# A change to a kernel

A Trainium2 kernel in raw Bass. Each change is traced through the code before it is run; then its result is given, and at the end why.

## The inputs

From the reference program:

~~~python
D_MODEL = 1024
BATCH = 1
SEQ = 256
DEPTH = 1
D_CONV = D_MODEL
CONV_WIDTH = 31
N_HEADS = 8
HEAD_DIM = 64
V_DIM = 2 * HEAD_DIM
ROT_DIM = HEAD_DIM // 4
ROPE_THETA = 500000.0
Q_BLOCK = 128
QK_W = N_HEADS * 2 * HEAD_DIM
V_W = N_HEADS * V_DIM
N_EXPERTS = 32
TOP_K = 4
D_FF = D_MODEL
SWIGLU_ALPHA = 1.702
SWIGLU_LIMIT = 7.0
EPS = 1e-6
IN_COLS = 2 * D_CONV + 2 * QK_W + V_W + 2 * D_MODEL
kernel_name = 'hybrid_conformer_diffattn_moe_block'
_drawn_inputs = setup_inputs
def setup_inputs(seed: int = 0) -> dict:
    key = jax.random.key(seed)
    ks = jax.random.split(key, 32)
    f32 = jnp.float32
    L = DEPTH
    def nrm(k, shape, scale):
        return jax.random.normal(k, shape, f32) * scale
    return {
        'x': nrm(ks[0], (BATCH, SEQ, D_MODEL), 1.0),
        'c': nrm(ks[1], (BATCH, D_MODEL), 1.0),
        'positions': (jnp.arange(SEQ, dtype=jnp.int32)[None, :]
                      + jax.random.randint(ks[2], (BATCH, 1), 0, 1024, dtype=jnp.int32)),
        'w_ada': nrm(ks[3], (L, D_MODEL, 6 * D_MODEL), 0.5 * D_MODEL ** -0.5),
        'b_ada': nrm(ks[4], (L, 6 * D_MODEL), 0.02),
        'norm1_g': 1.0 + nrm(ks[5], (L, D_MODEL), 0.1),
        'w_in': nrm(ks[6], (L, D_MODEL, IN_COLS), D_MODEL ** -0.5),
        'conv_w': nrm(ks[7], (L, CONV_WIDTH, D_CONV), CONV_WIDTH ** -0.5),
        'conv_b': nrm(ks[8], (L, D_CONV), 0.02),
        'conv_ln_g': 1.0 + nrm(ks[9], (L, D_CONV), 0.1),
        'conv_ln_b': nrm(ks[10], (L, D_CONV), 0.02),
        'w_conv_out': nrm(ks[11], (L, D_CONV, D_MODEL), D_CONV ** -0.5),
        'b_conv_out': nrm(ks[12], (L, D_MODEL), 0.02),
        'q_norm_g': 1.0 + nrm(ks[13], (L, HEAD_DIM), 0.1),
        'k_norm_g': 1.0 + nrm(ks[14], (L, HEAD_DIM), 0.1),
        'lambda_q1': nrm(ks[15], (L, HEAD_DIM), 0.1),
        'lambda_k1': nrm(ks[16], (L, HEAD_DIM), 0.1),
        'lambda_q2': nrm(ks[17], (L, HEAD_DIM), 0.1),
        'lambda_k2': nrm(ks[18], (L, HEAD_DIM), 0.1),
        'subln_g': 1.0 + nrm(ks[19], (L, V_DIM), 0.1),
        'w_attn_out': nrm(ks[20], (L, V_W, D_MODEL), V_W ** -0.5),
        'b_gate': nrm(ks[21], (L, 2 * D_MODEL), 0.02),
        'w_o': nrm(ks[22], (L, D_MODEL, D_MODEL), D_MODEL ** -0.5),
        'norm2_g': 1.0 + nrm(ks[23], (L, D_MODEL), 0.1),
        'w_router': nrm(ks[24], (L, D_MODEL, N_EXPERTS), D_MODEL ** -0.5),
        'b_router': nrm(ks[25], (L, N_EXPERTS), 0.01),
        'w_up': nrm(ks[26], (L, N_EXPERTS, D_MODEL, 2 * D_FF), D_MODEL ** -0.5),
        'b_up': nrm(ks[27], (L, N_EXPERTS, 2 * D_FF), 0.02),
        'w_down': nrm(ks[28], (L, N_EXPERTS, D_FF, D_MODEL), D_FF ** -0.5),
        'b_down': nrm(ks[29], (L, N_EXPERTS, D_MODEL), 0.02),
    }
def setup_inputs(seed=0):
    import zlib
    import numpy as np
    out = dict(_drawn_inputs(seed))
    spreads = {}
    factors = {'conv_b': 6.231,
     'conv_ln_g': 3.539,
     'conv_ln_b': 8.0,
     'b_conv_out': 6.887,
     'q_norm_g': 4.637,
     'k_norm_g': 5.349,
     'lambda_q1': 6.327,
     'lambda_k1': 8.0,
     'lambda_q2': 6.476,
     'lambda_k2': 8.0,
     'subln_g': 2.964,
     'b_gate': 8.0,
     'b_router': 4.571,
     'b_up': 8.0,
     'b_down': 8.0}
    for name, (base, spread) in spreads.items():
        noise = np.random.default_rng([zlib.crc32(name.encode()), seed]).standard_normal(out[name].shape)
        drawn = base * np.exp(spread * noise) if base else spread * noise
        out[name] = __import__('jax').numpy.asarray(drawn.astype(out[name].dtype))
    for name, factor in factors.items():
        out[name] = (out[name] * factor).astype(out[name].dtype)
    return out
~~~

## The kernel

This version passes the check below. Parts that the changes do not touch are left out, as marked.

~~~python
import math
from contextlib import ExitStack
import concourse.bass as bass
from concourse import mybir
F32 = mybir.dt.float32
BF16 = mybir.dt.bfloat16
I32 = mybir.dt.int32
U32 = mybir.dt.uint32
ALU = mybir.AluOpType
ACT = mybir.ActivationFunctionType
AX = mybir.AxisListType.X
P = 128
T = 256
TT = T // P
D = 1024
KD = D // P
NB = 512
HEADS = 8
HD = 64
# ... lines 20 to 27 left out
SLOTS = 32
# ... lines 29 to 41 left out
GATE_SLOT, VALUE_SLOT, HEAD_SLOT, CONV_SLOT, SMALL_SLOT, ROW_SLOT = 6, 7, 8, 9, 10, 11
# ... lines 43 to 54 left out
def build(nc, x, c, positions, w_ada, b_ada, norm1_g, w_in, conv_w, conv_b, conv_ln_g, conv_ln_b,
# ... lines 56 to 58 left out
    with ctx:
        def sb(name, shape, dt=F32):
            return ctx.enter_context(nc.sbuf_tensor(name, shape, dt))
        def sem(name):
            return ctx.enter_context(nc.semaphore(name))
# ... lines 64 to 68 left out
        u_conv = sb("u_conv", [P, KD, PAD + T])
# ... lines 70 to 92 left out
        oT = buf_c[:, :, :].rearrange("p a b -> p (a b)").rearrange("p (k t) -> p k t", k=KD)
# ... lines 94 to 139 left out
        gate1 = area_k[:, 592:592 + D]
# ... lines 141 to 152 left out
        modrow2 = slot(ROW_SLOT, 0, 2 * NB).rearrange("p (a n) -> p a n", a=2)
# ... lines 154 to 158 left out
        ones = small([P, P])
# ... lines 160 to 202 left out
        PS = [ctx.enter_context(nc.psum_tensor(f"bank{i}", [P, NB], F32)) for i in range(8)]
        UP, GX, DOWN, TR = PS[0], PS[1], PS[2], PS[3]
        Y = PS[4:8]
        blk_full = [sem(f"blk_full{i}") for i in range(RING)]
        w_full = [sem(f"w_full{i}") for i in range(NSLOT)]
        chunk_used = [sem(f"chunk{j}_used") for j in range(CHUNKS)]
        in_c, in_x, in_rows, in_cols, in_taps, in_small, in_bias, in_moe, in_rows2 = (
            sem(n) for n in ("in_c", "in_x", "in_rows", "in_cols", "in_taps", "in_small", "in_bias", "in_moe", "in_rows2"))
        in_eb = [sem(f"in_eb{i}") for i in range(3)]
        made = sem("constants_made")
        zeroed = sem("bias_rows_zeroed")
        c_ready, xT_done = (sem(n) for n in ("c_ready", "xT_done"))
        place_ready, ends_ready, r0_ready, r0_sum = (sem(n) for n in ("place_ready", "ends_ready", "r0_ready", "r0_sum"))
        conv_in = [sem(f"conv_rows{i}_in") for i in range(4)]
        row_done, row_kept, col_done, mod1_ready, vec_done, quarter_done, lo_full, lo_free = (
            sem(n) for n in ("row_done", "row_kept", "col_done", "mod1_ready", "vec_done", "quarter_done",
                             "lo_full", "lo_free"))
        xn_ready, h1T_low, h1T_high = (sem(n) for n in ("xn_ready", "h1T_low", "h1T_high"))
        bank_full = [sem(f"bank_full{i}") for i in range(4)]
        bank_free = [sem(f"bank_free{i}") for i in range(4)]
        glu_sig, qk_ready, rope_ready, rope_arg = (sem(n) for n in ("glu_sig", "qk_ready", "rope_ready", "rope_arg"))
        qk_sum, qk_rms, qk_rec = sem("qk_sum"), sem("qk_rms"), sem("qk_rec")
        act_step, dve_step, x_ssq = sem("act_step"), sem("dve_step"), sem("x_ssq")
        sc_full, s_max, exp_done, pa_ready, o_ready = (
            sem(n) for n in ("sc_full", "s_max", "exp_done", "pa_ready", "o_ready"))
        on_ready, lam_arg = (
            sem(n) for n in ("on_ready", "lam_arg"))
        conv_done, csq_ready, ln_ready, sw_sig, sw_lin, swish_ready = (
            sem(n) for n in ("conv_done", "csq_ready", "ln_ready", "sw_sig", "sw_lin", "swish_ready"))
        gate_ready, mixed, h_sq, h_rms, ws_ready, b2_done, pos0_ready = (
            sem(n) for n in ("gate_ready", "mixed", "h_sq", "h_rms", "ws_ready", "b2_done", "pos0_ready"))
        lg_ready, tw_ready, routed_ready, comb_ready, m_ready, oh_ready, units_ready = (
            sem(n) for n in ("lg_ready", "tw_ready", "routed_ready", "comb_ready", "m_ready",
                             "oh_ready", "units_ready"))
# ... lines 237 to 242 stand in the diff
            sem(n) for n in ("glu_ready", "sg_ready", "act_ready", "t_done", "actT_ready", "oe_ready", "combined"))
        UP_DONE, DOWN_DONE = chunk_used[3], chunk_used[5]
        out_left, out_right, stored, u_step = sem("out_left"), sem("out_right"), sem("stored"), sem("u_step")
        def block_of(w, col):
            return w[0, :, col:col + NB].rearrange("(k p) n -> p k n", p=P)
        def ada_block(col, i):
            return w_ada[0, :, col:col + 4 * NB].rearrange("(p k) n -> p k n", k=KD)[:, 2 * i:2 * i + 2, :]
# ... lines 250 to 254 left out
        ADA0 = [0, 0]
        QK0 = len(blocks)
        blocks += [block_of(w_in, NB * i) for i in range(4, 8)]
        V0 = len(blocks)
        blocks += [block_of(w_in, NB * i) for i in range(8, 10)]
        GATE0 = len(blocks)
        blocks += [block_of(w_in, NB * i) for i in range(10, 14)]
        ADA0[1] = len(blocks)
        blocks += [ada_block(8 * NB, i) for i in range(4)]
        COUT0 = len(blocks)
        blocks += [block_of(w_conv_out, 0), block_of(w_conv_out, NB)]
        AOUT0 = len(blocks)
        blocks += [block_of(w_attn_out, 0), block_of(w_attn_out, NB)]
        ADA0[0] = len(blocks)
        blocks += [ada_block(4 * NB, i) for i in range(4)]
        WO0 = len(blocks)
# ... lines 271 to 274 left out
        def blk(n, k=KD):
            return W[:, place(n) * BLOCKF:(place(n) + 1) * BLOCKF].rearrange("p (k n) -> p k n", k=k)
# ... lines 277 to 284 left out
        used = {}
        def used_by(n, use):
            used[n] = (bank_full[use % 4], use // 4 + 1)
# ... lines 288 to 299 left out
        order = [("conv", i) for i in range(4, 8)]
        order += [("qk", i) for i in range(8)]
        order += [("v", i) for i in range(4)] + [("qkT", i) for i in range(8)]
        for h in range(HEADS):
            if h >= 2:
                order += [("o", h - 2)]
            order += [("gate", h)]
            if h:
                order += [("aT", h - 1)]
            if h == MEAN_AT:
                order += [("mean", 0)]
# ... lines 311 to 320 stand in the diff
        CONV_USE = use_of["conv", 4] - 4
# ... lines 322 to 333 stand in the diff
        units_bank, units_full = PS[END_USE % 4], sem("units_full")
        assert GA_USE % 4 == 1
        MEAN_USE, VAR_USE = use_of["mean", 0], use_of["var", 0]
        def gate_use(h):
            return use_of["gate", h]
        def aT_use(h):
            return use_of["aT", h]
        def o_use(h):
            return use_of["o", h]
        for i in range(4):
            used[FIRST_ADA[i]] = (row_done, i + 1)
        for i in range(2):
            used[FIRST_CONV[i]] = ((quarter_done, 2), (lo_full, 4))[i]
        for i in range(3):
            for gi in range(2):
# ... lines 349 to 363 stand in the diff
            return PS[4 + k] if k < 4 else bank(CONV_USE + k)
        def full(eng, use):
            eng.wait_ge(bank_full[use % 4], use // 4 + 1)
        def freed(eng, use):
            eng.wait_ge(bank_free[use % 4], use // 4 + 1)
        def fill(pe, use):
            if use >= 4:
                pe.wait_ge(bank_free[use % 4], use // 4)
# ... lines 372 to 375 left out
        def _(sp):
            sp.dma_start(cT[:], c.rearrange("b (p k) -> p (b k)", k=KD)).then_inc(in_c, 16)
            sp.dma_start(x_tok[:], x[0].rearrange("(t p) d -> p t d", p=P)).then_inc(in_x, 16)
            for i in range(4):
                for m in range(2):
                    n, dst, src = first_ada(i, m)
                    sp.dma_start(dst, src).then_inc(blk_full[place(n)], 16)
                if i == 0:
                    sp.wait_ge(zeroed, 1)
                    for m in range(2):
                        rows = b_ada[0, D * m:D * m + D].rearrange("(i j c) -> j i c", i=4, j=2)
                        dst = ada_bias[64 * m:64 * m + 64:32, 0, :].rearrange("j (i c) -> j i c", i=4)
                        sp.dma_start(dst, rows).then_inc(in_rows, 16)
                for h in range(2):
                    src = w_in[0, T * i:T * i + T, D * h:D * h + NB].rearrange("(k p) n -> p k n", p=P)
                    sp.dma_start(first_conv(i)[:, :, h, :], src).then_inc(conv_in[i], 16)
            def load_chunk(e, j):
# ... lines 393 to 395 left out
                else:
                    src = w_down[0, e, NB * (j - 4):NB * (j - 4) + NB, :].rearrange("(p r) n -> p (r n)", r=4)
                    dst = wslot(e, j)
                if (e, j) == (EXPERTS - 1, CHUNKS - 1):
                    sp.dma_start(dst[:, 0:2 * D], src[:, 0:2 * D]).then_inc(w_full[chunk_slot(e, j)], 16)
                    sp.dma_start(dst[:, 2 * D:4 * D], src[:, 2 * D:4 * D]).then_inc(last_rows, 16)
                else:
                    sp.dma_start(dst, src).then_inc(w_full[chunk_slot(e, j)], 16)
            def load_bias(piece):
                src = b_up[0, :, D * piece:D * piece + D] if piece < 2 else b_down[0]
                for q in range(3):
                    sp.dma_start(ebias_in[piece][32 * q:32 * q + 32, :], src).then_inc(in_eb[piece], 16)
            for n, src in enumerate(blocks):
                if n < RING:
                    continue
                if n == ADA0[1] + 1:
                    for piece in range(3):
                        load_bias(piece)
# ... lines 414 to 425 stand in the diff
                dst = blk(n, src.shape[1])
                for half in range(parts_of(n)):
                    pair = parts_of(n) == 2
                    sp.dma_start(dst[:, :, T * half:T * half + T] if pair else dst,
                                 src[:, :, half, :] if pair else src).then_inc(blk_full[place(n)], 16)
            sp.wait_ge(*used[ADA0[0] + 2])
            load_chunk(0, 4)
            full(sp, YA_USE + 3)
            load_chunk(0, 5)
            sp.wait_ge(mixed, 4)
            load_chunk(1, 0)
            sp.wait_ge(*used[ADA0[0] + 3])
# ... lines 438 to 446 stand in the diff
            load_chunk(1, 4)
            full(sp, RK_USE)
            sp.wait_ge(comb_ready, 1)
            load_chunk(1, 5)
            sp.wait_ge(ends_ready, 1)
            for e in range(EXPERTS - AHEAD):
                end = sp.value_load(unit_ends[0:1, e:e + 1], min_val=e + 1, max_val=UCOLS - 1)
                for j in range(CHUNKS):
                    sp.wait_ge(chunk_used[j], end)
                    load_chunk(e + AHEAD, j)
            for q in (0, 1):
                sp.wait_ge(out_left, q + 1)
                sp.dma_start(out_quarter(q), x_tok[:, :, T * q:T * q + T]).then_inc(stored, 16)
            sp.wait_ge(stored, 16 * 2 * TT)
        @block.gpsimd
        def _(pool):
            g = nc.gpsimd
            n = 0
            def step(ins):
                nonlocal n
                n += 1
                ins.then_inc(made, 1)
                pool.wait_ge(made, n)
# ... lines 470 to 502 left out
            def part(ins, sem_, n):
                ins.then_inc(sem_, 1)
                pool.wait_ge(sem_, n)
            def parts(dst, src, sem_, n):
                part(g.tensor_copy(dst[0:96, :], src[0:96, :]), sem_, n + 1)
                part(g.tensor_tensor(src[0:96, :], src[0:96, :], dst[0:96, :], ALU.subtract), sem_, n + 2)
                for q in (1, 2):
                    rows = slice(32 * q, 32 * q + 32)
                    part(g.tensor_copy(dst[rows, :], src[rows, :]), sem_, n + 2 + q)
                part(g.tensor_tensor(dst[64:96, :], src[64:96, :], dst[64:96, :], ALU.subtract), sem_, n + PARTS)
            for k in range(KD):
                pool.wait_ge(sw_sig, k + 1)
                g.tensor_scalar(conv_acc[:, k, :], conv_acc[:, k, :], cols[:, 8 + k:9 + k], cols[:, 16 + k:17 + k],
                                ALU.mult, ALU.add).then_inc(sw_lin, 1)
                pool.wait_ge(sw_lin, k + 1)
                g.tensor_tensor(conv_acc[:, k, :], conv_acc[:, k, :], u_conv[:, k, 0:T], ALU.mult).then_inc(swish_ready, 1)
            pool.wait_ge(swish_ready, KD)
# ... lines 520 to 526 stand in the diff
            pool.wait_ge(h_sq, 4)
            g.tensor_copy(place_s, iota_s).then_inc(place_ready, 1)
            pool.wait_ge(bank_full[LGT_USE % 4], LGT_USE // 4 + 1)
            g.memset(Cmb, 0.0).then_inc(cmb_ready, 1)
# ... lines 531 to 533 left out
        def _(act_e):
            s = nc.scalar
            def load(dst, src, into):
                act_e.dma_start(dst, src).then_inc(into, 16)
# ... lines 538 to 540 left out
            for i, w in enumerate((conv_b, conv_ln_g, conv_ln_b)):
                load(col_rows[8 * i:8 * i + 8, :], w[0].rearrange("(k p) -> k p", p=P), in_cols)
            load(col_rows[24:25, :], subln_g, in_cols)
            load(col_rows[40:56, :], b_gate[0].rearrange("(k p) -> k p", p=P), in_cols2)
            load(col_rows[56:64, :], b_conv_out[0].rearrange("(k p) -> k p", p=P), in_cols2)
            load(col_rows[32:40, :], norm1_g[0].rearrange("(k p) -> k p", p=P), in_cols2)
            load(norm2_rows, norm2_g[0].rearrange("(k c) -> k c", c=T), in_cols2)
            for i, w in enumerate((q_norm_g, k_norm_g)):
                for half in range(2):
# ... lines 550 to 595 left out
            for i in range(8):
                use, tt, col = QK_USE + i, i % 2, NB * ((i // 2) % 2)
                full(act_e, use)
                for g in range(8):
                    at = slice(HD * g, HD * g + HD)
                    s.activation(qk_sq[:, at], bank(use)[:, at], ACT.Square, accum_out=qk_ss[:, 0, g:g + 1]).then_inc(qk_sum, 1)
# ... lines 602 to 610 left out
                ins.then_inc(bank_free[use % 4], 1)
            for i in range(4):
                full(act_e, V_USE[i])
                s.copy(v_tok[:, i % 2, NB * (i // 2):NB * (i // 2) + NB], bank(V_USE[i])[:, :]).then_inc(
                    bank_free[V_USE[i] % 4], 1)
            for i in range(8):
# ... lines 617 to 620 left out
                ins.then_inc(bank_free[(QKT_USE + i) % 4], 1)
            def keep_aT(h):
                use = aT_use(h)
                full(act_e, use)
                s.copy(aT[:], bank(use)[:, 0:384]).then_inc(bank_free[use % 4], 1)
# ... lines 626 to 632 left out
            for h in range(HEADS):
                par = h % 2
                act_e.wait_ge(s_max, h + 1)
                for part in range(2):
                    sc = PS[4 + 2 * par + part]
                    for blk_q, (a, b) in enumerate(((0, P), (P, 3 * P))):
                        at = 2 * blk_q + part
                        s.activation(pr[:, par, part, a:b], sc[:, a:b], ACT.Exp, scale=HD ** -0.5,
                                     bias=smax[:, par, at:at + 1], accum_out=ssum[:, par, at:at + 1]).then_inc(exp_done, 1)
# ... lines 642 to 646 left out
                s.activation(gates[:, 2 * h + 1, :], bank(use)[:, T:2 * T], ACT.Identity,
                             bias=cols[:, 41 + 2 * h:42 + 2 * h]).then_inc(bank_free[use % 4], 1)
                if h == MEAN_AT + 1:
                    act_e.wait_ge(bank_free[MEAN_USE % 4], MEAN_USE // 4 + 1)
                    s.activation(u_conv[:, :, 0:T], conv_acc[:], ACT.Square).then_inc(csq_ready, 1)
                if h == VAR_AT:
                    full(act_e, VAR_USE)
                    s.activation(ln_std[:], bank(VAR_USE)[:, 0:T], ACT.Sqrt, scale=1.0 / D, bias=eps[:]).then_inc(
                        bank_free[VAR_USE % 4], 1)
# ... lines 656 to 668 left out
            open_gates(1)
            for i in range(4):
                full(act_e, OT_USE + i)
                s.activation(oT[:, 4 * (i % 2):4 * (i % 2) + 4, P * (i // 2):P * (i // 2) + P],
# ... lines 673 to 688 stand in the diff
                             accum_out=h_ss[:, half, tt:tt + 1]).then_inc(h_sq, 1)
            def keep_x1T(i):
                tt, half = i // 2, i % 2
                full(act_e, X1T_USE[i])
                s.copy(x1T[:, 4 * half:4 * half + 4, P * tt:P * tt + P],
                       bank(X1T_USE[i])[:, :].rearrange("p (k t) -> p k t", k=4)).then_inc(bank_free[X1T_USE[i] % 4], 1)
# ... lines 695 to 705 left out
            full(act_e, LGT_USE)
            s.copy(lgT_sb, bank(LGT_USE)[:, 0:T]).then_inc(bank_free[LGT_USE % 4], 1)
# ... lines 708 to 713 left out
            s.copy(xg, GX[:, 0:T]).then_inc(xs_ready, 1)
            full(act_e, CT_USE)
            s.copy(combT, bank(CT_USE)[0:EXPERTS, 0:T]).then_inc(bank_free[CT_USE % 4], 1)
            act_e.wait_ge(ends_ready, 1)
            count = act_e.value_load(unit_ends[0:1, EXPERTS - 1:EXPERTS], min_val=EXPERTS, max_val=UCOLS - 1)
            with act_e.Fori(0, count) as u:
# ... lines 720 to 722 left out
                s.copy(xg, GX[:, 0:T]).then_inc(xs_ready, 1)
                act_e.wait_ge(t_done, u + 1)
                s.copy(actT, TR[:, 0:T].rearrange("p (r s) -> p r s", r=2)).then_inc(actT_ready, 1)
                s.copy(Cmb, TR[:, T:2 * T]).then_inc(cmb_ready, 1)
            for q in (2, 3):
                act_e.wait_ge(combined, q + 1)
                s.copy(x_tok[:, :, T * q:T * q + T], Y[q].rearrange("p (t n) -> p t n", t=TT)).then_inc(out_right, 1)
# ... lines 730 to 732 left out
        def _(dve):
            v = nc.vector
            n = 0
            def step(ins):
                nonlocal n
                n += 1
                ins.then_inc(dve_step, 1)
                dve.wait_ge(dve_step, n)
# ... lines 741 to 751 left out
            for i in range(4):
                dve.wait_ge(row_done, i + 1)
                v.tensor_tensor(modrow[:, P * i:P * i + P], PS[0][:, 0:P], ada_bias[:, 0, P * i:P * i + P],
                                ALU.add).then_inc(row_kept, 1)
                if i == 0:
                    dve.wait_ge(vec_done, 1)
                    step(v.tensor_copy(cols[:], PS[1][:, T:T + 72]))
                dve.wait_ge(col_done, i + 1)
                at = slice(2 * i, 2 * i + 2)
                step(v.tensor_copy(mod1[:, 0, at], PS[0][:, P:P + 64:32]))
                v.scalar_tensor_tensor(mod1[:, 1, at], PS[0][:, P + 64:2 * P:32], 1.0, cols[:, 32 + 2 * i:34 + 2 * i],
                                       ALU.add, ALU.mult).then_inc(mod1_ready, 1)
                dve.wait_ge(mod1_ready, i + 1)
                dve.wait_ge(xT_done, 2 + 2 * (i // 2))
                v.tensor_scalar(h1T[:, 2 * i + 1, :], PS[3][:, T * (i % 2):T * (i % 2) + T], mod1[:, 1, 2 * i + 1:2 * i + 2],
                                mod1[:, 0, 2 * i + 1:2 * i + 2], ALU.mult, ALU.add).then_inc(h1T_high, 1)
                if i == 0:
                    dve.wait_ge(vec_done, 2)
                    step(v.tensor_copy(convw[:], PS[1][:, 0:KD * TAPS]))
                    step(v.tensor_scalar(cols[:, 25:26], cols[:, 24:25], SUBLN, None, ALU.mult))
                    step(v.tensor_tensor(cols[:, 28:29], cols[:, 26:27], cols[:, 27:28], ALU.mult))
# ... lines 773 to 782 stand in the diff
                    dve.wait_ge(blk_full[place(ADA0[gi] + k // 2)], 16 * loads_before[ADA0[gi] + k // 2])
                if k:
                    dve.wait_ge(mod_summed[gi], k)
                    ins = v.scalar_tensor_tensor(w, w, c_act[:, k, 0:1], seen, ALU.mult, ALU.add)
                else:
                    ins = v.tensor_scalar(w, w, c_act[:, 0, 0:1], None, ALU.mult)
                ins.then_inc(mod_summed[gi], 1)
            def glu_tile(k):
                dve.wait_ge(glu_sig, k + 1)
                v.tensor_tensor(u_conv[:, k, PAD:PAD + T], conv_bank(k)[:, 0:T], sg_conv[:, k % 4, :],
                                ALU.mult).then_inc(lo_free if k < 4 else bank_free[(CONV_USE + k) % 4], 1)
            def tap(k, w):
                at = KD * w + k
                return convw[:, at:at + 1]
            def conv(pair, w0, w1):
                nonlocal n
                tiles = (2 * pair, 2 * pair + 1)
                if w0 == 0:
                    for k in tiles:
                        if k < 4:
                            dve.wait_ge(lo_free, k + 1)
                        else:
                            freed(dve, CONV_USE + k)
# ... lines 806 to 870 left out
            for i in range(8):
                use = QK_USE + i
                tt, col, which = i % 2, NB * ((i // 2) % 2), i // 4
# ... lines 874 to 877 left out
                freed(dve, use)
                dst = (q_tok, k_tok)[which][:, tt, col:col + NB].rearrange("p (g e) -> p g e", g=8)
# ... lines 880 to 883 left out
                step(ins)
                for j in range(2):
                    ins = v.tensor_tensor(dst[:, :, HALF * j:HALF * j + HALF], rot[:, 0, :, HALF * j:HALF * j + HALF],
# ... lines 887 to 894 stand in the diff
                step(v.tensor_tensor(tiles[:, 0:4, :], of[:, 0:4, :], of[:, 4:8, :], ALU.add))
                step(v.tensor_tensor(tiles[:, 0:2, :], tiles[:, 0:2, :], tiles[:, 2:4, :], ALU.add))
                v.tensor_tensor(out_, tiles[:, 0, :], tiles[:, 1, :], ALU.add).then_inc(conv_sum, 1)
            dve.wait_ge(conv_done, KD)
            sum_tiles(ln_std[:], conv_acc, u_conv[:, :, 0:T])
            def keep_o(h):
                use = o_use(h)
                if h == 0:
                    full(dve, QKT_USE + 7)
                full(dve, use)
                v.tensor_copy(o_tok[:, :, VD * h:VD * h + VD],
                              bank(use)[:, 0:2 * VD].rearrange("p (t e) -> p t e", t=2)).then_inc(bank_free[use % 4], 1)
            for h in range(HEADS):
                par = h % 2
                dve.wait_ge(sc_full, h + 1)
                for blk_q, (a, b) in enumerate(((0, P), (P, 3 * P))):
                    for part in range(2):
                        at = 2 * blk_q + part
                        sc = PS[4 + 2 * par + part][:, a:b]
                        ins = v.tensor_tensor_reduce(sc, sc, maskb[:, a:b], 1.0, MASKED, ALU.add, ALU.max,
                                                     smax[:, par, at:at + 1])
# ... lines 916 to 930 left out
                if h == MEAN_AT:
                    full(dve, MEAN_USE)
                    v.scalar_tensor_tensor(conv_acc[:], bank(MEAN_USE)[:, 0:T].unsqueeze(1).to_broadcast([P, KD, T]),
                                           -1.0 / D, conv_acc[:], ALU.mult, ALU.add).then_inc(bank_free[MEAN_USE % 4], 1)
# ... lines 935 to 937 left out
                if h == VAR_AT + 1:
                    dve.wait_ge(bank_free[VAR_USE % 4], VAR_USE // 4 + 1)
# ... lines 940 to 949 left out
            def mix_conv(i):
                full(dve, YC_USE[i])
                for j in range(2):
                    k = 2 * i + j
                    ins = v.scalar_tensor_tensor(gates[:, k, :], bank(YC_USE[i])[:, T * j:T * j + T], cols[:, 56 + k:57 + k],
                                                 gates[:, k, :], ALU.add, ALU.mult)
                ins.then_inc(bank_free[YC_USE[i] % 4], 1)
# ... lines 957 to 960 left out
            freed(dve, o_use(HEADS - 1))
            step(v.reciprocal(rstd[:], rstd[:]))
            v.tensor_tensor(o_tok[:].rearrange("p t (h e) -> p (t h) e", h=HEADS),
                            o_tok[:].rearrange("p t (h e) -> p (t h) e", h=HEADS),
                            rstd[:].unsqueeze(2).to_broadcast([P, 16, VD]), ALU.mult).then_inc(on_ready, 1)
# ... lines 966 to 974 stand in the diff
                full(dve, use)
                m = gates[:, 2 * i:2 * i + 2, :]
                ga = gates[:, KD + 2 * i:KD + 2 * i + 2, :]
                v.tensor_tensor(ga, ga, bank(use)[:, :].rearrange("p (c t) -> p c t", t=T), ALU.mult).then_inc(bank_free[use % 4], 1)
                freed(dve, use)
# ... lines 980 to 1002 stand in the diff
            v.tensor_tensor(wr_sum[0:1, :], wr_sum[0:1, :], br_b[0:1, :], ALU.add).then_inc(ws_ready, 1)
            v.tensor_tensor(wr[:], wr[:], mod2[:, 1, :].unsqueeze(2).to_broadcast([P, KD, EXPERTS]), ALU.mult).then_inc(ws_ready, 1)
            add_branch(1, 0)
            dve.wait_ge(h_sq, 3)
            v.tensor_scalar(h_bias[:], h_ss[:, 0, :], 1.0 / D, EPS, ALU.mult, ALU.add).then_inc(h_rms, 1)
# ... lines 1008 to 1010 left out
            full(dve, X1T_USE[3])
            v.tensor_copy(x1T[:, 4:8, P:2 * P], bank(X1T_USE[3])[:, :].rearrange("p (k t) -> p k t", k=4)).then_inc(
                bank_free[X1T_USE[3] % 4], 1)
# ... lines 1014 to 1019 left out
            full(dve, LG_USE)
            for tt in range(TT):
                ins = v.scalar_tensor_tensor(lg[:, tt, :], bank(LG_USE)[:, EXPERTS * tt:EXPERTS * tt + EXPERTS], rstd2[:, tt:tt + 1],
                                             b2[:], ALU.mult, ALU.add)
            ins.then_inc(bank_free[LG_USE % 4], 1)
            freed(dve, LG_USE)
# ... lines 1026 to 1040 left out
            v.tensor_scalar(pos0[:], bank(LG_USE)[:, P:P + TT], -ROUTED, None, ALU.add).then_inc(pos0_ready, 1)
# ... lines 1042 to 1053 left out
            v.tensor_scalar(rankT, bank(RK_USE)[0:EXPERTS, 0:T], -ROUTED, None, ALU.add).then_inc(bank_free[RK_USE % 4], 1)
# ... lines 1055 to 1061 left out
            v.tensor_copy(ecol[:, 3:5], bank(END_USE)[0:3 * EXPERTS, 0:2]).then_inc(bank_free[END_USE % 4], 1)
            freed(dve, END_USE)
# ... lines 1064 to 1068 left out
            def apply_mod(link, at, done):
                seen = GX[:, T:2 * T].rearrange("p (r g s) -> p r g s", r=2, g=GROUPS)
                to = xgT.rearrange("p r (g s) -> p r g s", g=GROUPS)
                link(v.tensor_tensor(to, seen, xg_scale.unsqueeze(3).to_broadcast([P, 2, GROUPS, SLOTS]), ALU.mult), at)
                v.tensor_tensor(to, to, xg_shift.unsqueeze(3).to_broadcast([P, 2, GROUPS, SLOTS]), ALU.add).then_inc(done, 1)
            dve.wait_ge(xt_done, 1)
            apply_mod(lambda ins, at: step(ins), 0, xm_ready)
# ... lines 1076 to 1080 left out
            def make_pick(u):
                for tt in range(TT):
                    ins = v.tensor_scalar(pick[:, tt, :], place_s[:, 0, :], upos[:, tt, bass.ds(u, 1)], rstd2[:, tt:tt + 1],
                                          ALU.is_equal, ALU.mult)
                ins.then_inc(pick_ready, 1)
            def make_sel(u):
                v.tensor_copy(sel, onehot[:, bass.ds(u, 1)].to_broadcast([3 * EXPERTS, SLOTS])).then_inc(sel_ready, 1)
            count = dve.value_load(unit_ends[0:1, EXPERTS - 1:EXPERTS], min_val=EXPERTS, max_val=UCOLS - 1)
            PER_UNIT = 3
            with dve.Fori(0, count) as u:
                def link(ins, k):
                    ins.then_inc(u_step, 1)
                    dve.wait_ge(u_step, u * PER_UNIT + k)
                dve.wait_ge(xt_done, u + 1)
# ... lines 1095 to 1105 left out
                link(v.scalar_tensor_tensor(lin, lin, 1.0, glu, ALU.add, ALU.mult), 2)
# ... lines 1107 to 1118 left out
        def _(pe):
# ... lines 1120 to 1131 left out
            def mod_col(i):
                pe.wait_ge(row_kept, i + 1)
                t.transpose(PS[0][:, P:2 * P], modrow[:, P * i:P * i + P], ident[:]).then_inc(col_done, 1)
# ... lines 1135 to 1169 left out
            for i in range(4):
# ... lines 1171 to 1174 left out
                if i == 0:
# ... lines 1176 to 1178 left out
                    t.transpose(PS[1][:, P:P + rest], convw_rows[0:rest, 1, :], ident[0:rest, 0:rest]).then_inc(vec_done, 1)
# ... lines 1180 to 1191 left out
            for k in range(4, KD):
# ... lines 1193 to 1196 left out
                for half in range(2):
                    at = T * half + P * (k % 2)
# ... lines 1199 to 1201 left out
                ins.then_inc(bank_full[use % 4], 1)
            def proj(use, lhsT, tt, n):
                fill(pe, use)
                for k in range(KD):
                    ins = t.matmul(bank(use)[:, :], lhsT[:, k, P * tt:P * tt + P], blk(n)[:, k, :],
                                   start=(k == 0), stop=(k == KD - 1))
                ins.then_inc(bank_full[use % 4], 1)
            def channels(use, n, c, j, rhs):
                at = P * (2 * c + j)
                for k in range(KD):
                    ins = t.matmul(bank(use)[:, T * j:T * j + T], blk(n)[:, k, at:at + P], rhs[:, k, :],
                                   start=(k == 0), stop=(k == KD - 1))
                if j == 1:
                    ins.then_inc(bank_full[use % 4], 1)
# ... lines 1216 to 1219 left out
            def value(i):
                if i % 2 == 0:
                    wait_block(V0 + i // 2)
                proj(V_USE[i], h1T, i % 2, V0 + i // 2)
# ... lines 1224 to 1246 stand in the diff
                src = (q_tok, k_tok)[i // 4]
                col = 2 * (i % 4)
                pe.wait_ge(qk_ready, 8 if i >= 4 else 4)
                for hh in range(2):
# ... lines 1251 to 1253 left out
                ins.then_inc(bank_full[use % 4], 1)
            def turn(h):
                use = aT_use(h)
                fill(pe, use)
# ... lines 1258 to 1260 left out
                ins.then_inc(bank_full[use % 4], 1)
            def attend(h):
                use = aT_use(h)
                fill(pe, o_use(h))
                pe.wait_ge(bank_free[use % 4], use // 4 + 1)
# ... lines 1266 to 1275 left out
            for i in range(4, 8):
                pe.wait_ge(bank_free[(QKT_USE + i) % 4], (QKT_USE + i) // 4 + 1)
            pe.wait_ge(lo_free, 4)
            for h in range(HEADS):
# ... lines 1280 to 1298 left out
                if h == MEAN_AT:
                    fill(pe, MEAN_USE)
                    pe.wait_ge(conv_sum, 1)
                    t.matmul(bank(MEAN_USE)[:, 0:T], ones[:], ln_std[:], start=True, stop=True).then_inc(
                        bank_full[MEAN_USE % 4], 1)
                if h == VAR_AT:
                    fill(pe, VAR_USE)
                    pe.wait_ge(conv_sum, 2)
                    t.matmul(bank(VAR_USE)[:, 0:T], ones[:], ln_std[:], start=True, stop=True).then_inc(
                        bank_full[VAR_USE % 4], 1)
            def conv_out(i):
                if i % 2 == 0:
                    wait_block(COUT0 + i // 2)
                fill(pe, YC_USE[i])
                for j in range(2):
                    channels(YC_USE[i], COUT0 + i // 2, i % 2, j, conv_acc)
            attend(HEADS - 2)
            turn(HEADS - 1)
            pe.wait_ge(swish_ready, KD)
            conv_out(0)
# ... lines 1319 to 1325 stand in the diff
                fill(pe, use)
                for k in range(4):
                    kk = 4 * (i % 2) + k
                    ins = t.transpose(bank(use)[:, P * k:P * k + P], o_tok[:, i // 2, P * kk:P * kk + P], ident[:])
                ins.then_inc(bank_full[use % 4], 1)
            conv_out(3)
            turn_rows(1)
            for i in range(4):
                pe.wait_ge(bank_free[(OT_USE + i) % 4], (OT_USE + i) // 4 + 1)
            for i in range(4):
                if i % 2 == 0:
                    wait_block(AOUT0 + i // 2)
                fill(pe, YA_USE + i)
# ... lines 1339 to 1345 stand in the diff
                    wait_block(n)
                for k in range(KD):
                    if i == 0 and k % 2 == 0:
                        pe.wait_ge(mixed, k // 2 + 1)
# ... lines 1350 to 1358 stand in the diff
                fill(pe, use)
                for j in range(4):
                    kk, r = 2 * half + j // 2, j % 2
                    ins = t.transpose(bank(use)[:, P * j:P * j + P],
                                      x_tok[:, tt, T * kk:T * kk + T].rearrange("p (c r) -> p r c", r=2)[:, r, :], ident[:])
                ins.then_inc(bank_full[use % 4], 1)
            def seed(q):
                t.matmul(Y[q].rearrange("p (t n) -> p t n", t=TT), ident[:], x_tok[:, :, T * q:T * q + T], start=True, stop=True,
# ... lines 1367 to 1372 stand in the diff
                freed(pe, X1T_USE[i])
            pe.wait_ge(ws_ready, 2)
            for r in range(2):
# ... lines 1376 to 1378 left out
            ins.then_inc(bank_full[LGT_USE % 4], 1)
            fill(pe, RK_USE)
            t.matmul(bank(RK_USE)[:, T + EXPERTS:T + 2 * EXPERTS], ones[:], wr_sum[:], start=True, stop=True).then_inc(b2_done, 1)
            fill(pe, LG_USE)
            freed(pe, LGT_USE)
# ... lines 1384 to 1386 left out
            ins.then_inc(bank_full[LG_USE % 4], 1)
            seed(1)
            freed(pe, LG_USE)
# ... lines 1390 to 1403 left out
            ins.then_inc(bank_full[RK_USE % 4], 1)
# ... lines 1405 to 1439 left out
            t.matmul(bank(END_USE)[0:1, 32:32 + EXPERTS], m_col[:, 0:1], late_tri[:, 0, 0, :],
                     start=True, stop=True).then_inc(bank_full[END_USE % 4], 1)
# ... lines 1442 to 1447 left out
            ins.then_inc(bank_full[CT_USE % 4], 1)
# ... lines 1449 to 1463 left out
            def unit(e, u):
# ... lines 1465 to 1490 left out
                for h in range(2):
                    w = down_chunk(e, h)
                    pe.wait_ge(w_full[chunk_slot(e, 4 + h)], chunk_landed(e, 4 + h))
                    for g in range(2):
                        if (e, h, g) == (EXPERTS - 1, 1, 1):
                            pe.wait_ge(last_rows, 16)
                        at = SLOTS * (2 * h + g)
# ... lines 1498 to 1530 left out
~~~

## The check

Each version is built for the chip and then run in the instruction-level simulator with its race detector on. The run must end, and the outputs must be finite and agree with the reference within bounds. A version can fail by a data race, a semaphore race, a deadlock, NaN or inf, wrong values, a read of memory that it has not written, or a refusal by the build. The simulator fills memory that was never written with NaN and refuses most reads of bytes that still belong to an earlier tile.

## Change 1, to the kernel above

~~~diff
--- before.py
+++ after.py
@@ -237,6 +237,9 @@
         mod_ready, ebias_ready, conv_sum, tables_kept, last_rows, in_cols2 = (
             sem(n) for n in ("mod_ready", "ebias_ready", "conv_sum", "tables_kept", "last_rows", "in_cols2"))
         mod_summed = [sem(f"mod_summed{gi}") for gi in range(2)]
+        gate_rows, gate_kept = sem("gate_rows"), sem("gate_kept")
+        rows_full, rows_kept, rows_turned, cols_kept = (
+            [sem(f"{n}{gi}") for gi in range(2)] for n in ("rows_full", "rows_kept", "rows_turned", "cols_kept"))
         pick_ready, pickw_ready, sel_ready, gathered, xs_ready, xt_done, xm_ready, cmb_ready = (
             sem(n) for n in ("pick_ready", "pickw_ready", "sel_ready", "gathered", "xs_ready", "xt_done", "xm_ready", "cmb_ready"))
         glu_ready, sg_ready, act_ready, t_done, actT_ready, oe_ready, combined = (
@@ -311,10 +314,10 @@
             if h == VAR_AT:
                 order += [("var", 0)]
         order += [("o", HEADS - 2), ("aT", HEADS - 1), ("y_conv", 0), ("o", HEADS - 1)]
-        order += [("y_conv", i) for i in (1, 2)] + [("ada", 1)]
-        order += [("oT", i) for i in range(4)] + [("y_conv", 3), ("mod2T", 1)]
+        order += [("y_conv", i) for i in (1, 2)]
+        order += [("oT", i) for i in range(4)] + [("y_conv", 3)]
         order += [("y_attn", i) for i in range(4)]
-        order += [("w_o", 0), ("w_o", 1), ("ada", 0), ("w_o", 2), ("mod2T", 0), ("w_o", 3)]
+        order += [("w_o", i) for i in range(4)]
         order += [("x1T", i) for i in range(4)]
         order += [(name, 0) for name in ("lgT", "logits", "rank", "gather", "ends", "combT")]
         use_of = {what: n for n, what in enumerate(order)}
@@ -322,12 +325,10 @@
         QK_USE = use_of["qk", 0]
         V_USE = [use_of["v", i] for i in range(4)]
         QKT_USE = use_of["qkT", 0]
-        ADA_USE = [use_of["ada", 0], use_of["ada", 1]]
         YC_USE = [use_of["y_conv", i] for i in range(4)]
         OT_USE = use_of["oT", 0]
         YA_USE = use_of["y_attn", 0]
-        WO_USE = [use_of["w_o", i] for i in range(4)]
-        M2T_USE = [use_of["mod2T", i] for i in range(2)]
+        WO_USE = use_of["w_o", 0]
         X1T_USE = [use_of["x1T", i] for i in range(4)]
         LGT_USE, LG_USE, RK_USE, GA_USE, END_USE, CT_USE = (
             use_of[n, 0] for n in ("lgT", "logits", "rank", "gather", "ends", "combT"))
@@ -349,15 +350,16 @@
                 used[ADA0[gi] + i] = (mod_summed[gi], 2 * i + 3)
         for i in (2, 3):
             used_by(CONV0 + i, CONV_USE + 2 * i + 1)
+        for gi in range(2):
+            used[ADA0[gi] + 3] = (rows_full[gi], 1)
         for i in range(4):
             used_by(QK0 + i, QK_USE + 2 * i + 1)
             used_by(GATE0 + i, gate_use(2 * i + 1))
         for i in range(2):
-            used_by(ADA0[i] + 3, ADA_USE[i])
             used_by(V0 + i, V_USE[2 * i + 1])
             used_by(COUT0 + i, YC_USE[2 * i + 1])
             used_by(AOUT0 + i, YA_USE + 2 * i + 1)
-            used_by(WO0 + i, WO_USE[2 + i])
+            used_by(WO0 + i, WO_USE + 2 + i)
         def bank(use):
             return PS[use % 4]
         def conv_bank(k):
@@ -414,12 +416,12 @@
                 if n == COUT0 + 1:
                     sp.wait_ge(sc_full, HEADS)
                     load_chunk(0, 0)
-                if n == WO0:
+                if n == ADA0[0] + 3:
                     full(sp, OT_USE + 3)
                     load_chunk(0, 1)
+                if n == WO0 + 1:
                     sp.wait_ge(*used[ADA0[0]])
                     load_chunk(0, 2)
-                if n == WO0 + 1:
                     sp.wait_ge(*used[ADA0[0] + 1])
                     load_chunk(0, 3)
                 sp.wait_ge(*used[n - RING])
@@ -438,9 +440,9 @@
             load_chunk(1, 1)
             sp.wait_ge(*used[WO0])
             load_chunk(1, 2)
-            sp.wait_ge(mod_ready, 16 * 12)
+            sp.wait_ge(mod_ready, 16 * 4)
             for gi in range(2):
-                full(sp, M2T_USE[gi])
+                sp.wait_ge(rows_turned[gi], 1)
             sp.wait_ge(ebias_ready, 3 * PARTS)
             load_chunk(1, 3)
             sp.wait_ge(*used[WO0 + 1])
@@ -520,7 +522,7 @@
             for kept, made_early in ((late_iota, iota_e[0:3 * EXPERTS, :]), (late_tri, tri[:]), (late_down, down_b[:]),
                                      (late_thr, thr[:])):
                 g.tensor_copy(kept, made_early).then_inc(tables_kept, 1)
-            pool.wait_ge(mod_summed[0], KD)
+            pool.wait_ge(mod_summed[1], KD)
             for piece in range(3):
                 pool.wait_ge(in_eb[piece], 48)
                 parts(ebias[:, D * piece:D * piece + D], ebias_in[piece], ebias_ready, PARTS * piece)
@@ -673,16 +675,16 @@
                              bank(OT_USE + i)[:, :].rearrange("p (k t) -> p k t", k=4), ACT.Copy,
                              scale=cols[:, 25:26]).then_inc(bank_free[(OT_USE + i) % 4], 1)
             act_e.wait_ge(swish_ready, KD)
-            for gi in range(2):
-                act_e.wait_ge(bank_free[ADA_USE[gi] % 4], ADA_USE[gi] // 4 + 1)
+            act_e.wait_ge(rows_kept[1], 1)
             for i in range(2):
-                for q in range(4):
-                    load(gate1[32 * q:32 * q + 32, NB * i:NB * i + NB], modrow2[32 * i:32 * i + 32, 0, :], mod_ready)
                 for q in range(2):
                     load(gate2[64 * i + 32 * q:64 * i + 32 * q + 32, :],
                          modrow2[64 + 32 * i:96 + 32 * i, 1, T * q:T * q + T], mod_ready)
+            for i in range(2):
+                act_e.wait_ge(gate_rows, i + 1)
+                s.copy(gate1[:, NB * i:NB * i + NB], PS[4 + i][:, :]).then_inc(gate_kept, 1)
             def square(tt, half):
-                freed(act_e, WO_USE[2 * tt + half])
+                freed(act_e, WO_USE + 2 * tt + half)
                 if tt or half:
                     act_e.wait_ge(h_sq, 2 * tt + half)
                 s.activation(junk, x_tok[:, tt, NB * half:NB * half + NB], ACT.Square,
@@ -773,10 +775,16 @@
                     for half in range(2):
                         step(v.memset(cols[HD * half:HD * half + ROT, 28:29], 1.0))
             def ada_row(gi):
-                use = ADA_USE[gi]
                 dve.wait_ge(in_rows2, 128)
-                full(dve, use)
-                v.tensor_tensor(modrow2[:, gi, :], bank(use)[:, :], modrow2[:, gi, :], ALU.add).then_inc(bank_free[use % 4], 1)
+                dve.wait_ge(rows_full[gi], 1)
+                part = slice(0 if gi else 64, P)
+                v.tensor_tensor(modrow2[part, gi, :], PS[6][part, :], modrow2[part, gi, :], ALU.add).then_inc(rows_kept[gi], 1)
+            def add_gate_bias(k, i):
+                part, at = slice(32 * i, 32 * i + 1), slice(NB * i, NB * i + NB)
+                w = blk(ADA0[0] + k // 2, 2)[:, k % 2, :]
+                dve.wait_ge(in_rows2, 128)
+                dve.wait_ge(mod_summed[0], k + 1)
+                step(v.tensor_tensor(w[part, at], w[part, at], modrow2[part, 0, :], ALU.add))
             def mod_product(gi, k):
                 w, seen = (blk(ADA0[gi] + j // 2, 2)[:, j % 2, :] for j in (k, max(k - 1, 0)))
                 if k % 2 == 0:
@@ -887,8 +895,8 @@
                                           rot[:, 1, :, HALF - HALF * j:ROT - HALF * j], ALU.add)
                 ins.then_inc(qk_ready, 1)
             conv(3, 2, TAPS)
-            def columns(gi, first):
-                return bank(M2T_USE[gi])[:, :].rearrange("p (h r q z) -> p q h r z", h=2, r=2, q=4)[:, first:first + 2, :, :, 0]
+            def columns(first):
+                return PS[7][:, :].rearrange("p (h r q z) -> p q h r z", h=2, r=2, q=4)[:, first:first + 2, :, :, 0]
             by_chunk = mod2[:, :, :].rearrange("p m (i h r) -> p m i h r", i=2, h=2)
             gain = cols[:, 64:72].rearrange("p (r i h) -> p i h r", r=2, i=2)
             def sum_tiles(out_, of, tiles):
@@ -966,9 +974,8 @@
             mix_conv(2)
             ada_row(1)
             mix_conv(3)
-            full(dve, M2T_USE[1])
-            v.scalar_tensor_tensor(by_chunk[:, 1, :, :, :], columns(1, 0), 1.0, gain, ALU.add, ALU.mult).then_inc(
-                bank_free[M2T_USE[1] % 4], 1)
+            dve.wait_ge(rows_turned[1], 1)
+            v.scalar_tensor_tensor(by_chunk[:, 1, :, :, :], columns(0), 1.0, gain, ALU.add, ALU.mult).then_inc(cols_kept[1], 1)
             dve.wait_ge(gate_ready, 2)
             for i in range(4):
                 use = YA_USE + i
@@ -980,23 +987,25 @@
                 v.tensor_tensor(mixT[:, 2 * i:2 * i + 2, :], m, ga, ALU.add).then_inc(mixed, 1)
                 for k in (2 * i, 2 * i + 1):
                     mod_product(0, k)
+                if i in (1, 2):
+                    add_gate_bias(2 * i + 1, i - 1)
             ada_row(0)
-            dve.wait_ge(mod_ready, 16 * 12)
             def add_branch(tt, half):
-                use = WO_USE[2 * tt + half]
+                use = WO_USE + 2 * tt + half
                 cs = slice(NB * half, NB * half + NB)
                 full(dve, use)
+                dve.wait_ge(gate_kept, half + 1)
                 step(v.tensor_tensor(bank(use)[:, :], bank(use)[:, :], gate1[:, cs], ALU.mult))
                 v.tensor_tensor(x_tok[:, tt, cs], x_tok[:, tt, cs], bank(use)[:, :], ALU.add).then_inc(bank_free[use % 4], 1)
             add_branch(0, 0)
             add_branch(0, 1)
-            full(dve, M2T_USE[0])
-            v.tensor_copy(by_chunk[:, 0, :, :, :], columns(0, 2)).then_inc(bank_free[M2T_USE[0] % 4], 1)
+            dve.wait_ge(rows_turned[0], 1)
+            v.tensor_copy(by_chunk[:, 0, :, :, :], columns(2)).then_inc(cols_kept[0], 1)
             dve.wait_ge(in_moe, 16)
             dve.wait_ge(in_bias, 16)
             dve.wait_ge(csq_ready, 1)
             for gi in range(2):
-                freed(dve, M2T_USE[gi])
+                dve.wait_ge(cols_kept[gi], 1)
             shifted = ln_std[:].rearrange("p (k e) -> p k e", e=EXPERTS)
             step(v.tensor_tensor(shifted, wr[:], mod2[:, 0, :].unsqueeze(2).to_broadcast([P, KD, EXPERTS]), ALU.mult))
             step(v.tensor_reduce(wr_sum[:], shifted.rearrange("p k e -> p e k"), axis=AX, op=ALU.add))
@@ -1224,23 +1233,24 @@
             for i in range(4):
                 value(i)
             def turn_rows(gi):
-                use = M2T_USE[gi]
-                fill(pe, use)
-                freed(pe, ADA_USE[gi])
+                pe.wait_ge(rows_kept[gi], 1)
                 for h in range(2):
                     for r in range(2):
-                        ins = t.transpose(bank(use)[:, P * (2 * h + r):P * (2 * h + r) + P],
+                        ins = t.transpose(PS[7][:, P * (2 * h + r):P * (2 * h + r) + P],
                                           modrow2[:, gi, T * h:T * h + T].rearrange("p (c r) -> p r c", r=2)[:, r, :], ident[:])
-                ins.then_inc(bank_full[use % 4], 1)
-            def sum_rows(gi):
-                use = ADA_USE[gi]
-                fill(pe, use)
-                pe.wait_ge(mod_summed[gi], KD)
+                ins.then_inc(rows_turned[gi], 1)
+            def sum_rows(gi, groups):
                 total = blk(ADA0[gi] + 3, 2)[:, 1, :]
-                for q in range(4):
-                    ins = t.matmul(bank(use)[32 * q:32 * q + 32, :], ones[:, 0:32], total[:, NB * q:NB * q + NB],
+                for q in groups:
+                    ins = t.matmul(PS[6][32 * q:32 * q + 32, :], ones[:, 0:32], total[:, NB * q:NB * q + NB],
                                    start=True, stop=True)
-                ins.then_inc(bank_full[use % 4], 1)
+                return ins
+            def spread_gates():
+                pe.wait_ge(mod_summed[0], KD)
+                total = blk(ADA0[0] + 3, 2)[:, 1, :]
+                for i in range(2):
+                    t.matmul(PS[4 + i][:, :], ones[:], total[:, NB * i:NB * i + NB], start=True, stop=True).then_inc(gate_rows, 1)
+                sum_rows(0, (2, 3)).then_inc(rows_full[0], 1)
             for i in range(8):
                 use = QKT_USE + i
                 fill(pe, use)
@@ -1319,7 +1329,8 @@
             attend(HEADS - 1)
             for i in (1, 2):
                 conv_out(i)
-            sum_rows(1)
+            pe.wait_ge(mod_summed[1], KD)
+            sum_rows(1, range(4)).then_inc(rows_full[1], 1)
             pe.wait_ge(on_ready, 1)
             for i in range(4):
                 use = OT_USE + i
@@ -1339,7 +1350,7 @@
                 for j in range(2):
                     channels(YA_USE + i, AOUT0 + i // 2, i % 2, j, oT)
             for i in range(4):
-                use = WO_USE[i]
+                use = WO_USE + i
                 fill(pe, use)
                 tt, n = i // 2, WO0 + i % 2
                 if i < 2:
@@ -1350,9 +1361,10 @@
                     ins = t.matmul(bank(use)[:, :], mixT[:, k, P * tt:P * tt + P], blk(n)[:, k, :],
                                    start=(k == 0), stop=(k == KD - 1))
                 ins.then_inc(bank_full[use % 4], 1)
+                if i == 0:
+                    spread_gates()
                 if i == 1:
-                    sum_rows(0)
-                if i == 2:
+                    pe.wait_ge(cols_kept[1], 1)
                     turn_rows(0)
             def turn_x1(i):
                 use, tt, half = X1T_USE[i], i // 2, i % 2
@@ -1367,6 +1379,7 @@
                          skip_group_check=True)
             for i in range(4):
                 turn_x1(i)
+            pe.wait_ge(gate_kept, 2)
             seed(0)
             fill(pe, LGT_USE)
             for i in range(4):
~~~

### Trace

1. The hunks, in order.
- New semaphores `gate_rows`, `gate_kept`, and pairs `rows_full`, `rows_kept`, `rows_turned`, `cols_kept`.
- `order` loses two `ada` and two `mod2T` uses of the PS[0..3] rotation; `WO_USE` becomes a number.
- `used[ADA0[gi] + 3]` moves to `rows_full[gi]`.
- SP: chunk (0,1) moves to `ADA0[0] + 3`, chunk (0,2) to `WO0 + 1`; waits before chunk (1,3) become `mod_ready` 64 and `rows_turned`.
- GpSimd waits on `mod_summed[1]` rather than `[0]`.
- ACT: `gate1` comes from PS[4], PS[5] by copy, no longer by 8 DMAs; `gate2` keeps 4 DMAs.
- DVE: `ada_row` reads PS[6]; `add_gate_bias` is new; `columns` reads PS[7]; `dve.wait_ge(mod_ready, 16 * 12)` is gone; `add_branch` waits `gate_kept`.
- PE: `turn_rows` to PS[7], `sum_rows` to PS[6], `spread_gates` to PS[4..5], and a wait before `seed(0)`.

2. Rotation. The tail is now y_conv0, o7, y_conv1, y_conv2, oT0..3, y_conv3, y_attn0..3, w_o0..3, x1T0..3, lgT. Four uses left, so everything from x1T on keeps its bank and `GA_USE % 4 == 1` still holds. Does x1T0 still follow its residual add? `fill` for x1T i waits for the use four earlier, which is w_o i, freed by the `add_branch` of the same tt and half. The new spacing orders it directly.

3. Deadlock among PE, DVE, ACT and SP? PE reaches oT3 after y_conv2, needing `mix_conv(2)`, whose own wait is for y_conv2. `ada_row(1)` needs `rows_full[1]`, incremented before oT. `turn_rows(1)` needs `rows_kept[1]`, which DVE gives before `mix_conv(3)`. `spread_gates` after w_o0 needs `mod_summed[0]` at 8, given in the y_attn loop. SP at `WO0 + 1` waits for `mod_summed[0]` 3 and 5, whose blocks `ADA0[0]..+2` were issued earlier. At `ADA0[0] + 3` SP waits for oT3, which needs none of the later blocks. No cycle is seen.

4. PS[6] and PS[7] carried the scores of head 7 (par 1). Is `sum_rows(1)` ordered after the exp reads? It follows `attend(HEADS - 1)`, whose operand comes from `turn(7)`; the wait inside `turn` is in left-out lines, but the data dependence of aT on the exponentials makes one necessary. PS[4], PS[5] carried head 6 and are reused later still.

5. PS[6] again: `sum_rows(0, (2, 3))` overwrites quadrants that `ada_row(1)` read; PE passed `rows_kept[1]` in `turn_rows(1)`. PS[7]: `turn_rows(0)` follows `pe.wait_ge(cols_kept[1], 1)`. PS[4]: `seed(0)` follows `gate_kept` 2. Later seeds follow on the same queue; PS[6] and PS[7] were last read by `ada_row(0)` (its `rows_kept[0]` is waited by PE) and by the `columns(2)` copy, which DVE waits through `cols_kept` before giving `ws_ready`. Each 32-partition sum is its own quadrant, so the Trainium skill's page on PSUM keeps those `start=True` groups independent.

6. `add_gate_bias`. Trip i=1: k=3, rows 0:1, columns 0:512, after `mod_summed[0]` ≥ 4. Trip i=2: k=5, row 32, columns 512:1024, after ≥ 6. Product 4 reads block product 3 as `seen`, so the bias enters the running sum once; `step` orders the write. The ones-matmul adds partitions, so one row carries the bias exactly once. Does the block get overwritten meanwhile? Block 1 is released at count 5 and block 2 at 7, both after the add. Inputs both start at partition 32i, one quadrant, so no mixed-quadrant operands.

7. `ada_row(0)` covers rows 64..127, matching the quadrants that PE summed. `turn_rows(0)` also turns rows 0..63, which hold only bias, but `columns(2)` picks the q groups 2 and 3. Values agree.

8. ACT copies `gate1` from PS[4+i] after `gate_rows` i+1, each incremented by its own matmul. DVE waits `gate_kept` half+1. For `gate1` the removed `mod_ready` wait is replaced.

9. The removed wait covered twelve DMAs: eight to `gate1` and four to `gate2`. What covers `gate2` now? The writes are `load(gate2[64 * i + 32 * q:...], modrow2[...], mod_ready)` on the ACT queue, reaching 64 at completion. The printed waits on `mod_ready` are now only SP's `sp.wait_ge(mod_ready, 16 * 4)`, guarding reuse of modrow2.

10. Could a left-out line hold another wait? Left-out lines are unchanged by the diff. A hidden wait for 192 would now never be met; a hidden wait for 64 would formerly have been met by a mixture of gate1 and gate2 loads. So a proper hidden wait is improbable. The consumer is also left out: `gate2` has four 32-row groups of 256 columns, the layout of the down output, so its reader should be the step making `oe` in the unit loop, on an engine reading PSUM.

11. Is there an indirect order? SP after 64 issues chunk (1,3), then (1,4), (1,5). PE waits for those `w_full` in expert 1. For expert 0 the chunks (0,4) and (0,5) are issued before SP's `mod_ready` wait, so unit 0's down matmuls inherit nothing from it. ACT issued the DMAs, but the skill's DMA page makes the full completion semaphore the ordering available; issuing says nothing of landing. DVE's own chain through `gate_kept` proves only that ACT copied after issuing. So the first unit's read of `gate2` is unordered with the four DMA writes, on every schedule, if no other wait exists.

12. GpSimd's earlier start at `mod_summed[1]`: `ebias` is written sooner. Its placement is left out, so whether it overlaps something still live then cannot be settled here; that is a second, smaller race risk.

13. Weighing. Rotation, score banks, bias sum and waits for `gate1` hold. The loss is of the `gate2` completion wait when DVE's count of 12 loads went, with only SP left waiting. The DMAs probably land long before in time, so values would be right, but the race detector should report the DMA write against the unit-0 read. The forecast is a data race; what remains in favour of a pass is an unseen ordering in the left-out unit code.

Verdict before the run: it fails with a data race (chance of passing: 24 in 100).

### Result

The version failed with a data race.

~~~text
RaceCondition: Single-core race (core 0)
READ(u_conv) without proper synchronization with prior op WRITE(u_conv) that updates mod_ready to 16, but this READ only waited on mod_ready >= 0. The prior op is SDMA packets on HWDGE queue of Activation (qActDynamicHW) engines 0,1,2,3,4,5,6,7,8,9,10,11,12,13,14,15 (#33 on engine 0).
Prior Instruction I-1367 : ACT DMACopy wait:S[rows_kept1]>=1 out=[dt.float32@u_conv_set+1616:[[2288, 32], [1, 256]]] in=[dt.float32@weights_set+3191296:[[49152, 32], [1, 256]]] queue=qActDynamicHW mode=Copy oob_is_err=True cce_op=AluOpType.bypass single_packet=False ant_dge_precooked=False  update:S[mod_ready]+=16
Current Instruction I-2618 : DVE TensorTensor wait:S[chunk5_used]>=R[DVE_tmp_2543] out=[dt.float32@buf_d_set+1536:[[2048, 128], [1, 256]]] in=[dt.float32@bank2_set:[[512, 128], [1, 256]], dt.float32@u_conv_set+1616:[[2288, 128], [1, 256]]] op=AluOpType.mult  update:S[oe_ready]++1
~~~

## Trying a fix

Steps 9 and 11 found it. I-1367 is a `gate2` load of ACT that takes `mod_ready` to 16; I-2618 is DVE's multiply giving `oe_ready`, having waited for 0. DVE must wait for all four loads, 64; the removed wait's place precedes every unit.

~~~diff
--- before.py
+++ after.py
@@ -991,4 +991,5 @@
                     add_gate_bias(2 * i + 1, i - 1)
             ada_row(0)
+            dve.wait_ge(mod_ready, 16 * 4)
             def add_branch(tt, half):
                 use = WO_USE + 2 * tt + half
~~~

Only four loads now raise `mod_ready`, so 64 is both reachable and the full count. ACT issues them after `rows_kept[1]` and before its `gate_rows` waits, and DVE gives `rows_kept[1]` earlier, so no cycle appears. The run had already reached the first unit's output multiply, which clears much of the changed schedule. What remains is a fault later in the unit loop, or wrong values from the new bias path. Chance of passing: 88 in 100.

The patched version passed the check.

The run confirms that a DVE wait for all four loads removes the race and leaves no later failure in the simulator; the patched version was not run on a chip. The patch cures the fault. It stands earlier than the reader needs, so it also orders `add_branch`, which does not read `gate2`, after the `gate2` loads. By the code, a wait just before `with dve.Fori(0, count) as u:` would also do.

## Why change 1 failed

The Trainium skill's DMA page gives the deciding rule: DMA data has landed only once its completion semaphore has its full count. A wait for that count ahead of the reader, on the reader's own engine, orders the read after the DMA. Before the change, DVE's `dve.wait_ge(mod_ready, 16 * 12)` ahead of `add_branch` covered all the loads, those into `gate2` included.

On a chip the read could equally take stale gates, since no semaphore orders it; how likely that is was not run.

The trace in hindsight. The forecast before the first run was right. Step 9 decided it, and step 11 closed the indirect path through SP; both hold.

Steps 10, 11 and 13 rested on left-out lines: the reader of `gate2` was inferred from its layout, and the absence of a hidden wait was argued as probable. The message settles both for DVE's read.

Step 4's argument that aT's data dependence protects the score banks played no part in the result. Step 12's doubt about the earlier GpSimd start is settled for the simulator only: the patched version keeps `pool.wait_ge(mod_summed[1], KD)` and passes.

To carry over. When a wait for the joint count of several DMAs is deleted, list the destination of each of those DMAs that remains and find a wait for its full count on the path to that buffer's first reader; a wait on another engine helps only if the reader in turn waits for something that engine does after its own wait.
